# A change to a kernel

A Trainium2 kernel in raw Bass. Each change is traced through the code before it is run; then its result is given, and at the end why.

## The inputs

From the reference program:

~~~python
D_MODEL = 1024
BATCH = 1
SEQ = 256
DEPTH = 1
MEM_LEN = 256
D_CONV = D_MODEL
CONV_KERNEL = 31
D_SHORT = D_MODEL
SHORT_KERNEL = 3
D_POOL = D_MODEL
POOL_WINDOWS = (2, 4, 8, 16)
N_POOL_GROUPS = 4
POOL_GROUP = D_POOL // N_POOL_GROUPS
N_BRANCHES = 3
D_IN_PROJ = 2 * D_CONV + 3 * D_SHORT + D_POOL + N_BRANCHES * D_MODEL
N_XHEADS = 4
XHEAD_DIM = D_MODEL // N_XHEADS
N_EXPERTS = 32
TOP_K = 4
D_EXPERT = D_MODEL
SWIGLU_LIMIT = 7.0
SWIGLU_ALPHA = 1.702
EXPERT_BLOCK = 128
DEEPNORM_ALPHA = float((2 * DEPTH) ** 0.25)
DEEPNORM_BETA = float((8 * DEPTH) ** -0.25)
LN_EPS = 1e-5
DEPTH_2 = 2
HEAD_DIM = 64
N_SB_HEADS = 8
N_MOBA_HEADS = 8
N_ATT_HEADS = N_SB_HEADS + N_MOBA_HEADS
ATT_W = N_ATT_HEADS * HEAD_DIM
SB_QBLOCK = 128
MOBA_BLOCK = 256
MOBA_TOPK = 3
MOBA_QBLOCK = 32
N_RET_HEADS = 4
RET_DK = D_MODEL // N_RET_HEADS
RET_DV = 2 * RET_DK
RET_QK_W = N_RET_HEADS * RET_DK
RET_V_W = N_RET_HEADS * RET_DV
RET_CHUNK = 128
D_FF = -(-8 * D_MODEL // 768) * 256
def setup_inputs(seed=0):
    out = dict(first_inputs(seed))
    for name, value in second_inputs(seed + 1).items():
        if name != "x":
            out[name + "_2"] = value
    return out
def setup_inputs(seed=0):
    import zlib
    import numpy as np
    out = dict(_drawn_inputs(seed))
    spreads = {}
    factors = {'mem_ln_g': 4.962,
     'mem_ln_b': 2.891,
     'ln_a_b': 4.214,
     'b_a_out': 3.791,
     'b_gu': 8.0,
     'b_down': 8.0,
     'ret_gn_2': 2.883}
    for name, (base, spread) in spreads.items():
        noise = np.random.default_rng([zlib.crc32(name.encode()), seed]).standard_normal(out[name].shape)
        drawn = base * np.exp(spread * noise) if base else spread * noise
        out[name] = __import__('jax').numpy.asarray(drawn.astype(out[name].dtype))
    for name, factor in factors.items():
        out[name] = (out[name] * factor).astype(out[name].dtype)
    return out
~~~

## The kernel

This version passes the check below. Parts that the changes do not touch are left out, as marked.

~~~python
from contextlib import ExitStack
import concourse.bass as bass
import numpy as np
from concourse import mybir
F32 = mybir.dt.float32
F32R = mybir.dt.float32r
I32 = mybir.dt.int32
U32 = mybir.dt.uint32
ALU = mybir.AluOpType
ACT = mybir.ActivationFunctionType
AX_X = mybir.AxisListType.X
P = 128
D = 1024
T = 256
DC = D // P
TT = T // P
COLS = 512
RING = 4
HIGHS = 3
ERING = 6
HALF = COLS // 2
# ... lines 22 to 26 left out
NEXP, TOPK = 32, 4
CAP = 64
# ... lines 29 to 37 left out
ADA_SETS = (range(0, 12), range(12, 14), range(14, 16), range(16, 24))
ADA_SUMS = len(ADA_SETS[3])
# ... lines 40 to 44 left out
PARAMS = [("b_in", 72), ("conv_a_w", TAPS_A * DC), ("conv_b_w", TAPS_B * DC), ("mem_ln_g", DC), ("mem_ln_b", DC),
          ("conv_a_b", DC), ("ln_a_g", DC), ("ln_a_b", DC), ("b_a_out", DC), ("pool_scale", DC), ("ln1_g", DC),
          ("ln1_b", DC), ("ln2_g", DC), ("ln2_b", DC), ("c_2", DC),
          ("norm_gains_2", 4 * DC), ("ret_gn_2", 16), ("ada_b_2", 96), ("b_gu", NEXP * 16)]
# ... lines 49 to 53 left out
CONST1 = [("ident", P), ("later", P), ("before", P), ("slot", P), ("band", len(WINDOWS) * BAND), ("router_b", NEXP)]
# ... lines 55 to 73 left out
class Plan:
    def __init__(self):
        self.tiles = []
# ... lines 77 to 81 left out
        self.loaded = [0] * RING
        self.stops = []
        self.shift = 0
    def tile(self, parts):
        t = Tile(parts)
        t.n = len(self.tiles)
        t.slot = (t.n + self.shift) % RING
        self.loaded[t.slot] += 16 * len(parts) - (0 if t.n else 16)
        t.loaded = self.loaded[t.slot]
        self.tiles.append(t)
# ... lines 92 to 94 left out
    def block(self, parts, rows=D, token=False, before_last=None, by_half=False):
# ... lines 96 to 100 left out
        for k0 in range(0, rows, D):
            k1 = min(k0 + D, rows)
# ... lines 103 to 120 left out
        for j, g in enumerate(b.groups):
            last = b.units[-1] if token else b.units[-2 + j]
            self.done[g], self.unit_of[g] = last.done - (1 - j if token else 0), last.n
# ... lines 124 to 136 left out
def build_program(nc, a, consts1, consts2, decay, params, rows, out):
    with ExitStack() as ctx:
# ... lines 139 to 141 left out
        def sem(name):
            if name not in sems:
                sems[name] = ctx.enter_context(nc.semaphore(name))
            return sems[name]
        bank = [ctx.enter_context(nc.psum_tensor(f"bank{i}", [P, 512], F32)) for i in range(4)]
        pair = [ctx.enter_context(nc.psum_tensor(f"pair{i}", [P, 1024], F32)) for i in range(2)]
        bank += [pair[i // 2][:, 512 * (i % 2):512 * (i % 2 + 1)] for i in range(4)]
        heads2 = [p[:, :].rearrange("p (b n) -> p b n", b=2)[:, :, 0:384] for p in reversed(pair)]
        ring = [sb(f"ring{i}", [P, DC, COLS]) for i in range(ERING)]
        slot_bytes = DC * COLS * 4
        ring_at = nc.sbuf_base - ERING * slot_bytes
        def alias(name, shape, offset):
            return nc.alloc_sbuf_tensor_at(name, shape, F32R, offset=offset)
        ring_low = [alias(f"ring_low{i}", [P, DC, COLS], ring_at + i * slot_bytes) for i in range(RING)]
        w_high = [alias(f"w_high{i}", [P, DC, HALF], ring_at + RING * slot_bytes + i * slot_bytes // 2) for i in range(2)]
        w_high.append(sb("w_high2", [P, DC, HALF], F32R))
# ... lines 158 to 163 stand in the diff
        arena_r = alias("arena_r", [P, 9 * DC * T], arena_at)
        a_pad = sb("a_pad", [P, DC, T + TAPS_A - 1])
        cv_pad = sb("cv_pad", [P, DC, T + TAPS_B - 1])
        par = sb("par", [P, NPARAM])
        c1 = sb("c1", [P, NC1])
        ones = sb("ones", [P, P])
        ones_at = sb("ones_at", [P, 32 + ADA_SUMS - 1])
        eps = sb("eps", [P, 3])
        rstd = sb("rstd", [P, T])
        small = sb("small", [P, 64])
        silu_c = sb("silu_c", [P, 32 * DC + ADA_WIDTH - 1])
        rows4 = sb("rows4", [P, ADA_WIDTH])
        mod = sb("mod", [P, 96])
# ... lines 177 to 187 left out
        ident = k1("ident")
# ... lines 189 to 204 left out
        O_SIG, O_GB, O_GC, O_V, O_POOL, O_G = D, 2 * D, 3 * D, 4 * D, 5 * D, 6 * D
# ... lines 206 to 212 left out
        def ada_tiles(n):
            for _ in range(n):
# ... lines 215 to 221 left out
                elif i < ADA_SETS[3].start:
# ... lines 223 to 239 left out
        for i in range(2):
            plan_gate("c", 2 * D, i)
            branch_out["c", i] = Block()
            branch_out["c", i].groups = plan_products(2)
        for i in range(2):
            plan_gate("b", D, i)
# ... lines 246 to 280 left out
        N1, PRODUCTS1, UNITS1 = len(plan.tiles), plan.products, len(plan.units)
# ... lines 282 to 291 left out
        ak.append(plan.block([(qkv_w, D, 512)]))
        av.append(plan.block([(qkv_w, 2 * D, 512)], token=True))
        aq.append(plan.block([(qkv_w, 512, 512)]))
        ak.append(plan.block([(qkv_w, D + 512, 512)]))
# ... lines 296 to 298 left out
        av.append(plan.block([(qkv_w, 2 * D + 512, 512)], token=True))
# ... lines 300 to 324 left out
        turn_h.append(plan.turn())
        rq = [plan.block([(ret_w, 512 * i, 512)]) for i in range(2)]
        rk = [plan.block([(ret_w, D + 512 * i, 512)]) for i in range(2)]
        rv = [plan.block([(ret_w, 2 * D + 512 * i, 512)], token=True) for i in range(4)]
        rg, ret_turn = [], []
        for i in range(RH):
            rg.append(plan.block([(ret_w, 4 * D + 512 * i, 512)]))
            ret_turn.append(plan_products(2))
        ro = [plan.block([(a["ret_w_o_2"][0], 512 * i, 512)], rows=2 * D, token=True, by_half=i == 1) for i in range(2)]
        plan_feed_forward(1)
        plan.stop()
        loaded = [sem(f"loaded{i}") for i in range(RING)]
        evac = [sem(f"evacuated{i}") for i in range(BANKS)]
# ... lines 338 to 344 stand in the diff
        held_loaded = [sem(f"expert_loaded{i}") for i in range(len(flat))]
        steady = first_slots + [RING, RING + 1]
        def taken(e, part):
            return (6 * e + part - 2 if part < RING else 6 * e + part + 4) if not isinstance(e, int) or e else (
                part if part < RING else part + 4)
        first_held = [UNDER, SPARE, RING + 1] + first_slots + [RING, FRONT]
        steady_from = NEXP // 2
        first_tiles = sorted((taken(e, part), e, part) for e in range(steady_from + 1) for part in range(6))
        first_tiles = first_tiles[0:taken(steady_from + 1, 0)]
        places, loads, held_by, extra, step = {}, [0] * len(flat), {}, 0, 0
        for n, e, part in first_tiles:
            while first_held[step % len(first_held)] >= ERING and extra == EXTRA_USES:
                step += 1
            b = first_held[step % len(first_held)]
            step, extra = step + 1, extra + (b >= ERING)
            loads[b] += 1
            places[e, part] = b, loads[b], held_by.get(b)
# ... lines 362 to 373 stand in the diff
                return b, n + behind[b]
            return steady[part], e
        last_slots = first_slots[0:2]
        def at(t):
            return ring[t.slot]
        def ahead(g):
            u = plan.unit_of[g]
            return min([u + HIGHS - 1] + [stop for stop in plan.stops if stop >= u])
        def raw_part(u):
            if u.token:
                return at(u.tile)[:, u.k_in:u.k_in + u.kc, :]
            return at(u.tile)[:, 0:u.kc, u.j * HALF:(u.j + 1) * HALF]
        def low_part(u):
# ... lines 387 to 389 left out
        def high_part(u):
            high = w_high[u.n % HIGHS]
            if u.token:
                return high[:, :, :].rearrange("p c n -> p (c n)").rearrange("p (k n) -> p k n", n=COLS)[:, 0:u.kc, :]
# ... lines 394 to 402 left out
        def row(t):
# ... lines 404 to 408 left out
        xg_s, xgT = cut(e0, 512), cut(e0 + 512, 512).rearrange("p (h c j) -> p h c j", h=2, c=4)
# ... lines 410 to 420 left out
        bdown = cv_pad[:, :, :].rearrange("p c t -> p (c t)")[:, RH * T:RH * T + D]
# ... lines 422 to 429 left out
        MAXIT = T // CAP * NEXP
# ... lines 431 to 467 left out
        ada_sums = beside[:, 0:2 * D].rearrange("p (s n) -> p s n", s=4)
        lent = beside.rearrange("p (k n) -> p k n", k=DC)
        cv_flat = cv_pad[:, :, :].rearrange("p c t -> p (c t)")
        early_sums = [cv_flat[:, RH * T:RH * T + COLS], cv_flat[:, RH * T + COLS:RH * T + 2 * COLS], ada_acc,
                      c2[:, NC2 + 256:NC2 + 256 + COLS], ada_acc]
# ... lines 473 to 480 left out
        row_end = cut(17408, D)
        gate_row, gate_diag = beside[:, 2 * D:3 * D], beside[:, 3 * D:4 * D]
        gated = [cut(DC * T + 512 * i, 512) for i in range(2)]
        junk, sums = cut(DC * T + 1024, D), small[:, 0:4]
# ... lines 485 to 527 left out
        def cols(name):
            return lambda c: pc(name, c)
        n_conv = Norm(conv, sq, conv, cols("ln_a_g"), cols("ln_a_b"), ones, 0)
        def mcol(layer, j):
            return lambda c: mod[:, 48 * layer + DC * j + c:48 * layer + DC * j + c + 1]
        def scol(k):
            return lambda c: gscale[:, DC * k + c:DC * k + c + 1]
        t_mem = Turn(turn_mem, mem_tok, cols("mem_ln_g"), cols("mem_ln_b"), memT)
        t_1 = Turn(turn_1, tokens(8), cols("ln1_g"), cols("ln1_b"), x1T)
        t_2 = Turn(turn_2, tokens(8), cols("ln2_g"), cols("ln2_b"), x2T)
        inv_diag = [k1("before"), k1("slot")]
        t_h = [Turn(turn_h[k], x_tok, scol(k), mcol(k // 2, 3 * (k % 2)), big(6), inv_diag) for k in range(4)]
        def turned_part(t, i, h):
            g = t.block.groups[2 * i + h]
            return g, [(t.dst[:, 4 * h + k, P * i:P * (i + 1)], bank[g % BANKS][:, P * k:P * (k + 1)], 4 * h + k)
                       for k in range(4)]
        block = ctx.enter_context(nc.Block())
# ... lines 545 to 551 stand in the diff
                rows_k, chunks_k = slice(512 * k, 512 * (k + 1)), slice(4 * k, 4 * (k + 1))
                sp.dma_start(xT[:, chunks_k, :],
                             a["xT"][rows_k, :].rearrange("(c p) t -> p c t", p=P)).then_inc(sem(f"x_in{k}"), 16)
                sp.dma_start(ring[plan.tiles[0].slot][:, chunks_k, first_col:first_col + HALF],
                             first[rows_k, :].rearrange("(k p) n -> p k n", p=P)).then_inc(sem(f"first_cols{k}"), 16)
            def load_tile(t):
                if t.n >= RING and not N1 <= t.n < N1 + RING:
                    for name, value in plan.tiles[t.n - RING].freed:
                        sp.wait_ge(sem(name), value)
                for w, at_col, kc in t.parts[0 if t.n else 1:]:
                    if w is None:
                        sp.dma_start(ring[t.slot][:, :, 0:256],
                                     a["pool_w"][0].rearrange("g (k p) n -> p (g k) n", p=P)).then_inc(loaded[t.slot], 16)
                    else:
# ... lines 566 to 574 stand in the diff
                else:
                    sp.dma_start(down_held[b], down_rows(e if row is None else row, part - RING)).then_inc(
                        held_loaded[b], 16)
            first_home = {places[e, part][0]: (e, part) for _, e, part in reversed(first_tiles)
                          if places[e, part][2] is None}
            def first_tile(b):
                e, part = first_home[b]
                expert_tile(e, part, b)
            load_tile(plan.tiles[0])
            sp.dma_start(par[:, :], params).then_inc(sem("par_in"), 16)
            for t in plan.tiles[1:4]:
                load_tile(t)
            sp.dma_start(mem_tok, a["mem"].rearrange("(i p) f -> p i f", p=P)).then_inc(sem("mem_in"), 16)
# ... lines 588 to 594 left out
            for t in plan.tiles[4:N1]:
                if t.n == xv[1].units[0].tile.n + 1:
                    sp.wait_ge(sem("mixed"), 12)
                    sp.dma_start(rows_1, rows[:, 0:2 * D]).then_inc(sem("rows_in"), 16)
# ... lines 599 to 613 left out
                if t.n == xo[1].units[0].tile.n:
# ... lines 615 to 617 left out
                    first_tile(RING + 1)
                    sp.wait_ge(sem("x_scores"), XHEADS)
                    sp.dma_start(rows_2, rows[:, 2 * D:4 * D]).then_inc(sem("rows_in"), 16)
            sp.wait_ge(sem("x_split"), s_attn[2])
            sp.dma_start(rw, a["router_w"][0].rearrange("(k p) e -> p k e", p=P)).then_inc(sem("router_in"), 16)
            sp.dma_start(bdown[0:NEXP, :], a["b_down"][0]).then_inc(sem("router_in"), 16)
            for slot in first_slots:
                for name, value in plan.tiles[last_of[slot]].freed:
                    sp.wait_ge(sem(name), value)
                first_tile(slot)
            sp.wait_ge(sem("mm_done"), xo[1].units[1].done)
            first_tile(RING)
            sp.wait_ge(sem("tok_ready"), TT * (t_2.n + 1))
            first_tile(FRONT)
# ... lines 632 to 648 stand in the diff
                sp.dma_start(down_held[slot][:, 0:part, :],
                             down_rows(NEXP - 1, k)[:, 0:part, :]).then_inc(held_loaded[slot], 16)
            sp.dma_start(down_held[last_slots[1]][:, 2:4, :], down_rows(NEXP - 1, 1)[:, 2:4, :]).then_inc(sem("last_rows"), 16)
            sp.wait_ge(sem("m_gather"), rest + 2)
            sp.dma_start(rows_3, rows[:, 4 * D:6 * D]).then_inc(sem("rows_in"), 16)
            for t in plan.tiles[N1:]:
                if t.n < N1 + RING:
                    k = first_slots.index(t.slot)
                    sp.wait_ge(sem("tiles_taken"), taken(rest + 1, k) + (7 if t.slot in last_slots else 1))
                if t.n == down[1][0].units[0].tile.n:
                    sp.wait_ge(sem("ret_split"), RH)
                    sp.dma_start(row_end, rows[:, 6 * D:7 * D]).then_inc(sem("rows_in"), 16)
                load_tile(t)
# ... lines 662 to 668 left out
        def _(pe):
# ... lines 670 to 678 left out
            def feature(b, x, units=(0, 1, 2, 3, 4, 5), turned=None):
                for u in [b.units[i] for i in units if i < len(b.units)]:
# ... lines 681 to 684 left out
                    if turned and u is b.units[0]:
# ... lines 686 to 716 left out
            def token(b, x, ready=None, units=(0, 1, 2, 3, 4, 5)):
                steps = [(b.units[k], i) for k in units if k < len(b.units) for i in range(TT)]
                if b.by_half and b.units[-1] is steps[-1][0]:
                    a0, a1, b0, b1 = steps[-4:]
                    steps[-4:] = [a0, b0, a1, b1]
                for u, i in steps:
# ... lines 723 to 727 left out
                    for k in range(u.kc):
# ... lines 729 to 731 left out
                        if i == 0 and ready is not None:
                            name, before, chunks = ready
                            pe.wait_ge(sem(name), before + kk // chunks + 1)
# ... lines 735 to 738 left out
            def turn(t, between=None):
                for i in range(TT):
# ... lines 741 to 743 left out
                    for h in range(2):
                        turned = open_group(t.block.groups[2 * i + h])
                        for k in range(4):
# ... lines 747 to 750 left out
                            else:
                                mm = pe.transpose(dst, x, ident)
# ... lines 753 to 768 left out
            def ada_product(i):
                s = [i in members for members in ADA_SETS].index(True)
                j, last = i - ADA_SETS[s].start, i == ADA_SETS[s].stop - 1
                arrived(ada[i])
                for k in range(DC):
                    o, at_col = 32 * (k % 4), 32 * k + ADA_WIDTH - 1 - j
                    mm = pe.matmul(ada_bank[s][o:o + 32, :], silu_c[:, at_col:at_col + 32], at(ada[i])[:, k, :],
                                   start=j == 0 and k < 4, stop=last and k >= 4, skip_group_check=True)
# ... lines 777 to 784 left out
            def ada_rows(h):
                last = h == ADA_SUMS // 4 - 1
                pe.wait_ge(sem("ones_at"), 1)
                pe.wait_ge(sem("ada_sum"), 4 * DC * (h + 1))
                for q in range(4):
                    at_col = ADA_SUMS - 1 - (4 * h + q)
                    mm = pe.matmul(ada_bank[3][32 * q:32 * q + 32, :], ones_at[:, at_col:at_col + 32], ada_sums[:, q, :],
                                   start=h == 0, stop=last, skip_group_check=True)
# ... lines 793 to 872 left out
            def x_turn(h):
                pe.wait_ge(sem("x_prob"), h + 1)
                for j in range(TT):
                    for i in range(TT):
                        mm = pe.transpose(bank[h][:, j * T + i * P:j * T + (i + 1) * P],
                                          half(prob[h])[:, i, j * P:(j + 1) * P], ident)
# ... lines 879 to 902 left out
            def logits(i):
                for g in turn_2.groups[2 * i:2 * i + 2]:
                    wait_evac(pe, g)
                for k in range(DC):
                    mm = pe.matmul(bank[5][:, i * NEXP:(i + 1) * NEXP], x2T[:, k, i * P:(i + 1) * P], rw[:, k, :],
# ... lines 908 to 914 left out
            pe.matmul(bank[3][:, 0:NEXP], k1("before"), mask[:, 0, :], start=True, stop=True)
            pe.matmul(bank[3][:, NEXP:2 * NEXP], ones[:, :], mask[:, 0, :], start=True, stop=False)
            pe.matmul(bank[3][:, NEXP:2 * NEXP], k1("before"), mask[:, 1, :], start=False,
                      stop=True).then_inc(sem("r_pos"), 1)
            pe.matmul(bank[2][:, 0:NEXP], ones[:, :], mask[:, 0, :], start=True, stop=False)
            pe.matmul(bank[2][:, 0:NEXP], ones[:, :], mask[:, 1, :], start=False, stop=True).then_inc(sem("r_totals"), 1)
            def gather(it, first=False):
                pe.wait_ge(sem("m_sel"), it + 1)
                for i in range(TT):
                    if first:
                        pe.wait_ge(sem("h_tok"), i + 1)
                    for o in range(2):
                        mm = pe.matmul(bank[4][64 * o:64 * o + 64, :], Ssel[i],
                                       h_tok[:, i, 512 * o:512 * o + 512], start=i == 0, stop=i == TT - 1)
                mm.then_inc(sem("m_gather"), 1)
# ... lines 930 to 948 stand in the diff
                for b in range(2):
                    pe.wait_ge(sem("m_gus"), it * 2 + (b + 1))
                    fours = gu_s[b].rearrange("p (m j) -> p j m", j=4)
                    for c in range(4):
                        mm = pe.transpose(bank[2 + b][:, c * P:(c + 1) * P], fours[:, c, :], ident)
                    mm.then_inc(sem("m_guturn"), 1)
            def turn_gates(e, dst=bank[5]):
                pe.wait_ge(sem("m_gsel"), e + 1)
# ... lines 957 to 966 stand in the diff
                        for o in range(2):
                            mm = pe.matmul(bank[7][64 * o:64 * o + 64, :], actT[:, k, :],
                                           down_held[b_in][:, j, 512 * o:512 * o + 512], start=k == 0, stop=k == DC - 1)
                    mm.then_inc(sem("tiles_taken"), 1)
            def down_last(e, t):
                s, loads_in = place(e, t)
# ... lines 973 to 979 stand in the diff
                    for o in range(2):
                        mm = pe.matmul(bank[1][64 * o:64 * o + 64, :], last_actT[:, k, :],
                                       down_held[s][:, j, 512 * o:512 * o + 512], start=k == 0, stop=k == DC - 1)
                mm.then_inc(sem("tiles_taken"), 1)
            def scatter(e):
                pe.wait_ge(sem("m_ys"), e + 1)
                pe.wait_ge(sem("m_gt"), e + 1)
                for q in range(4):
                    i, o = q // 2, 64 * (q % 2)
                    pe.matmul(bank[4 + q][:, :], GT[o:o + 64, i * P:(i + 1) * P], y_s[o:o + 64, :], start=True,
                              stop=True).then_inc(sem("m_scatter"), 1)
            def take_expert(it):
                pe.wait_ge(sem("m_xgT"), it + 1)
                expert_gate_up(it, (0, 1))
                pe.wait_ge(sem("m_acc"), it * 4)
                gather(it + 1)
                expert_gate_up(it, (2, 3))
                turn_inputs(it + 1)
            def finish_expert(e):
                turn_gates(e)
                down_proj(e)
# ... lines 1001 to 1007 left out
            expert_gate_up(0, range(RING))
            ada_reduce(0)
            pe.wait_ge(sem("r_gates"), 1)
            for i in range(TT):
                mm = pe.matmul(bank[5][0:NEXP, i * P:(i + 1) * P], gates[:, i, :], ident, start=True, stop=True)
# ... lines 1013 to 1022 left out
            rest = pe.value_load(nrounds[0:1, 1:2], min_val=NEXP - 2, max_val=T // CAP * NEXP - 2)
            def round_of(e):
                take_expert(e + 1)
                finish_expert(e)
                turn_halves(e + 1)
                pe.wait_ge(sem("m_xgT"), e + 3)
                scatter(e)
            for e in range(rounds_out):
                round_of(e)
            with pe.Fori(rounds_out, rest) as e:
                round_of(e)
            pe.wait_ge(sem("m_xgT"), rest + 2)
            expert_gate_up(rest + 1, (0, 1))
            pe.wait_ge(sem("m_acc"), rest * 4 + 4)
# ... lines 1037 to 1048 stand in the diff
            down_last(rest + 1, 1)
            pe.wait_ge(sem("m_acc"), rest * 4 + 8)
            scatter(rest + 1)
            def causal_out(dst, v_cols, probs, n_rows=P):
                pe.matmul(dst[:, 0:T], v_cols(0), probs[:, 0:T], start=True, stop=False)
                return pe.matmul(dst[:, P:T], v_cols(1), probs[:, T:T + P], start=False, stop=True)
            pe.wait_ge(sem("m_acc"), rest * 4 + 10)
            ada_product(12)
            turn(t_h[0], lambda: ada_product(13))
            def head_rows(j):
                return slice(HD * j, HD * j + HD)
            def sb_scores(p):
                wait_evac(pe, aq[0].groups[p // 2])
                wait_evac(pe, ak[0].groups[p // 2])
# ... lines 1063 to 1114 left out
            def soft_turn(m):
# ... lines 1116 to 1120 left out
                for j in range(2):
                    for i in range(3):
                        mm = pe.transpose(heads2[1][:, j, i * P:(i + 1) * P], soft[m % 2][:, j, i * P:(i + 1) * P], ident)
# ... lines 1124 to 1140 left out
            pe.wait_ge(sem("m_acc"), n * (4 * NEXP) + 4)
# ... lines 1142 to 1200 left out
            for b in rq + rk:
                feature(b, s_h[2], turned="h2" if b is rq[0] else None)
# ... lines 1203 to 1220 left out
            def ret_turned(h):
                pe.wait_ge(sem("gn_x"), h + 1)
                for q, g in enumerate(ret_turn[h]):
                    dst = open_group(g)
                    for ch in range(2):
                        for i in range(TT):
                            f = RV * h + P * (2 * q + ch)
                            mm = pe.transpose(dst[:, ch * T + i * P:ch * T + (i + 1) * P], ret_x[:, i, f:f + P], ident)
# ... lines 1229 to 1255 left out
        def _(act):
# ... lines 1257 to 1298 left out
            def sum_squares(i, o=None):
                adds[0] += 1
                act.wait_ge(sem("resid"), adds[0])
                if o is None:
# ... lines 1303 to 1306 left out
                if o == 0:
                    link(nc.scalar.activation(sums[:, i:i + 1], sums[:, i:i + 1], ACT.Identity, scale=1.0 / D,
                                              bias=eps[:, 1:2]))
            def rms_root(i, whole=False):
                stds[0] += 1
                nc.scalar.activation(inv[:, i:i + 1], sums[:, 2 + i:3 + i], ACT.Sqrt, scale=1.0 / D,
# ... lines 1313 to 1368 left out
            def norm_std(n):
# ... lines 1370 to 1372 left out
                nc.scalar.activation(rstd[:, :], bank[5][:, 0:T], ACT.Sqrt, scale=1.0 / D, bias=n.eps).then_inc(sem("ln_std"), 1)
# ... lines 1374 to 1397 left out
            for i, b in enumerate(glu):
                if i >= 2:
                    wait_evac(act, glu[i - 2].groups[1])
                group(b.groups[0], lambda ch, ps: nc.scalar.activation(
                    sg[i % 2][:, ch * T:(ch + 1) * T], ps, ACT.Sigmoid, bias=pc("b_in", O_SIG // P + 2 * i + ch)))
            high_until(units_of(cv[0])[1])
            for i, b in enumerate(cv):
                wait_evac(act, (glu[i + 2] if i < 2 else cv[i - 2]).groups[1])
                group(b.groups[0], lambda ch, ps: nc.scalar.activation(
                    sg[i % 2][:, ch * T:(ch + 1) * T], ps, ACT.Identity, bias=pc("b_in", O_GC // P + 2 * i + ch)))
            high_until(units_of(pi[0])[1])
            for i, b in enumerate(pi):
                for j, g in enumerate(b.groups):
                    group(g, lambda ch, ps: nc.scalar.activation(
                        pool_in[:, 4 * i + 2 * j + ch, :], ps, ACT.Identity,
                        bias=pc("b_in", O_POOL // P + 4 * i + 2 * j + ch)))
# ... lines 1414 to 1419 left out
            def branch_gates(name, k, i, off, dst):
                for j, g in enumerate(branch_gate[name, i].groups):
                    n = 4 * k + 2 * i + j
                    if n >= 2 and name != "a":
                        before = n - 2
                        wait_evac(act, branch_out["cb"[before // 4], before % 4 // 2].groups[before % 2])
                    group(g, lambda ch, ps: nc.scalar.activation(
                        dst[n % len(dst)][:, ch * T:(ch + 1) * T], ps, ACT.Sigmoid,
                        bias=pc("b_in", (O_G + off) // P + 4 * i + 2 * j + ch)))
            branch_gates("c", 0, 0, 2 * D, sg)
            wait_evac_all(act, gb)
            split_high("gate_b")
            branch_gates("c", 0, 1, 2 * D, sg)
            high_until(units_of(branch_gate["b", 0])[1])
            branch_gates("b", 1, 0, D, sg)
            highs_behind([branch_out["b", 0]])
            high_until(units_of(branch_gate["b", 1])[1])
            branch_gates("b", 1, 1, D, sg)
# ... lines 1438 to 1524 left out
            def rows_in(it):
                act.wait_ge(sem("m_gather"), it + 1)
                nc.scalar.activation(xg_s, bank[4][:, :], ACT.Copy).then_inc(sem("m_xg"), 1)
            def inputs_in(it):
                act.wait_ge(sem("m_xturn"), it + 1)
# ... lines 1530 to 1532 left out
            def halves_in(it):
                act.wait_ge(sem("tiles_taken"), taken(it, RING - 1) + 1)
                for b in range(2):
                    nc.scalar.activation(gu_s[b], bank[b][:, :], ACT.Copy).then_inc(sem("m_gus"), 1)
            def sigmoids(it):
                for b in range(2):
                    act.wait_ge(sem("m_gate"), it * 2 + (b + 1))
# ... lines 1540 to 1545 left out
            def outputs_in(e):
                act.wait_ge(sem("tiles_taken"), taken(e, RING + 1) + 1)
# ... lines 1548 to 1552 left out
            nc.scalar.activation(gateT[0:NEXP, :], bank[5][0:NEXP, 0:T], ACT.Copy).then_inc(sem("r_gateT_in"), 1)
# ... lines 1554 to 1558 left out
            rest = act.value_load(nrounds[0:1, 1:2], min_val=NEXP - 2, max_val=T // CAP * NEXP - 2)
            with act.Fori(0, rest) as e:
# ... lines 1561 to 1573 left out
            act.wait_ge(sem("tiles_taken"), taken(rest, RING + 1) + 3)
# ... lines 1575 to 1743 left out
        def _(dve):
# ... lines 1745 to 1765 left out
            def norm_centre(n):
                dve.wait_ge(sem("ln_mean"), n.c)
                V.scalar_tensor_tensor(out=n.src, in0=bcast(bank[4][:, 0:T], DC), scalar=-1.0 / D, in1=n.src, op0=ALU.mult,
# ... lines 1769 to 1832 left out
            def scale_diag(t, i):
                invert(i)
                V.tensor_scalar(t.scale[i], ident, inv[:, i:i + 1], None, ALU.mult).then_inc(sem("tok_ready"), 1)
# ... lines 1836 to 1860 left out
            def add_tokens(t, blocks, op):
                for o, b in enumerate(blocks):
# ... lines 1863 to 1871 left out
                    if t is t_1 and o == 0:
                        early_sum(8)
                if t is t_1:
# ... lines 1875 to 1898 left out
            def affine(i, src, row, dst, scale=None):
                sl = src[:, i, :]
                g, b = row[:, 0:D], row[:, D:2 * D]
                if scale is None:
# ... lines 1903 to 1923 left out
            for i, b in enumerate(glu):
# ... lines 1925 to 1930 left out
                for ch in range(2):
                    ins = V.scalar_tensor_tensor(out=a_pad[:, 2 * i + ch, TAPS_A - 1:],
                                                 in0=bank[g % BANKS][:, ch * T:(ch + 1) * T],
                                                 scalar=pc("b_in", 2 * i + ch),
# ... lines 1935 to 1970 left out
            for i, b in enumerate(cv):
# ... lines 1972 to 1975 left out
                gated_by(b.groups[1], b.groups[0], lambda ch, ps: V.scalar_tensor_tensor(
                    out=cv_pad[:, 2 * i + ch, TAPS_B - 1:], in0=ps, scalar=pc("b_in", O_V // P + 2 * i + ch),
# ... lines 1978 to 1984 left out
            V.tensor_reduce(rows4[:, :], ident.rearrange("p (g i) -> p i g", g=4)[:, 0:ADA_WIDTH, :], AX_X, ALU.add).then_inc(sem("rows4"), 1)
            for i, b in enumerate(gb):
                for j, n in enumerate(units_of(b)):
# ... lines 1988 to 1991 left out
                    for ch in range(2):
                        ins = V.scalar_tensor_tensor(out=gate_b[:, c + ch, :], in0=bank[g % BANKS][:, ch * T:(ch + 1) * T],
                                                     scalar=pc("b_in", O_GB // P + c + ch), in1=conv_b[:, c + ch, :],
# ... lines 1995 to 2111 left out
            def select(it):
                for i in range(TT):
                    ins = V.tensor_scalar(Ssel[i], slot[:, 0:CAP], pos_of[:, i, bass.ds(it, 1)], None, ALU.is_equal)
# ... lines 2115 to 2117 left out
            link(V.tensor_tensor(lg, bank[5][:, 0:2 * NEXP].rearrange("p (i e) -> p i e", i=2),
                                 k1("router_b", NEXP).rearrange("p (o e) -> p o e", o=1).to_broadcast([P, 2, NEXP]),
# ... lines 2120 to 2127 left out
            for k in range(TOPK):
                for i in range(TT):
                    if k == 0:
                        ins = V.tensor_scalar(mask[:, i, :], k1("slot", NEXP), idxf[:, i, 0:1], None, ALU.is_equal)
                    else:
                        ins = V.scalar_tensor_tensor(out=mask[:, i, :], in0=k1("slot", NEXP),
# ... lines 2134 to 2140 left out
            V.tensor_tensor(h_tok[:, 1, :], t_2.src[:, 1, :], rows_2[:, 0:D], ALU.mult).then_inc(sem("h_gain"), 1)
            dve.wait_ge(sem("r_pos"), 1)
            link(V.scalar_tensor_tensor(out=posr, in0=bank[3][:, 0:2 * NEXP].rearrange("p (i e) -> p i e", i=2),
                                        scalar=-FAR, in1=mask, op0=ALU.add, op1=ALU.mult))
            def positions(r):
                return V.tensor_scalar(pos_of[:, :, NEXP * r:NEXP * (r + 1)], posr, FAR - r * CAP, None, ALU.add)
# ... lines 2147 to 2149 left out
            V.tensor_tensor(h_tok[:, 1, :], h_tok[:, 1, :], rows_2[:, D:2 * D], ALU.add).then_inc(sem("h_tok"), 1)
            dve.wait_ge(sem("r_totals"), 1)
            V.tensor_reduce(cmax[:, 0:1], bank[2][:, 0:NEXP], AX_X, ALU.max).then_inc(sem("r_count"), 1)
# ... lines 2153 to 2162 left out
            for r in range(T // CAP):
                V.tensor_copy(gate_of[:, :, NEXP * r:NEXP * (r + 1)], gates)
# ... lines 2165 to 2170 left out
            link(V.tensor_scalar(over[:, 1:2], over[:, 0:1], float(NEXP), -2.0, ALU.mult, ALU.add))
# ... lines 2172 to 2182 left out
            def select_gated(it):
                for i in range(TT):
                    ins = V.tensor_scalar(Gsel[i], slot, pos_of[:, i, bass.ds(it, 1)], gate_of[:, i, bass.ds(it, 1)],
                                          ALU.is_equal, ALU.mult)
                ins.then_inc(sem("m_gsel"), 1)
            def activate(it, b, dst=actT):
# ... lines 2189 to 2191 left out
                e = it % NEXP
                bias = par[:, bass.ds(e * 16 + (PCOL["b_gu"] + 8 * b), 8)].rearrange(
                    "p (c o) -> p c o", o=1).to_broadcast([P, 8, CAP])
                dve.wait_ge(sem("m_guturn"), it * 2 + (b + 1))
                V.tensor_tensor(tv, bank[2 + b][:, :].rearrange("p (c j) -> p c j", c=8), bias,
                                ALU.add).then_inc(sem("m_vec"), 1)
                dve.wait_ge(sem("m_vec"), it * 6 + (3 * b + 1))
                V.tensor_scalar(gate, gate, LIMIT, None, ALU.min).then_inc(sem("m_gate"), 1)
                V.tensor_scalar(up, up, LIMIT, -LIMIT, ALU.min, ALU.max).then_inc(sem("m_vec"), 1)
                dve.wait_ge(sem("m_vec"), it * 6 + (3 * b + 2))
                dve.wait_ge(sem("m_gate"), it * 2 + (b + 1))
                V.scalar_tensor_tensor(out=up, in0=up, scalar=1.0, in1=gate, op0=ALU.add,
                                       op1=ALU.mult).then_inc(sem("m_vec"), 1)
                dve.wait_ge(sem("m_vec"), it * 6 + (3 * b + 3))
                dve.wait_ge(sem("m_sig"), it * 2 + (b + 1))
# ... lines 2207 to 2216 left out
            rest = dve.value_load(nrounds[0:1, 1:2], min_val=NEXP - 2, max_val=T // CAP * NEXP - 2)
            with dve.Fori(0, rest) as e:
# ... lines 2219 to 2237 left out
            g3, b3 = rows_3[:, 0:D], rows_3[:, D:2 * D]
# ... lines 2239 to 2256 left out
            def gate_diags(n, layer, j, name):
# ... lines 2258 to 2261 left out
                for c in range(DC):
                    ins = V.tensor_scalar(gate_diag[:, c * P:(c + 1) * P], ident, mcol(layer, j)(c), None, ALU.mult)
# ... lines 2264 to 2384 left out
            def add_gated(n, blocks, then, last=False):
                for o, b in enumerate(blocks):
                    for i, g in enumerate(b.groups):
# ... lines 2388 to 2393 left out
                        if o and i and not last:
# ... lines 2395 to 2398 left out
                if last:
# ... lines 2400 to 2516 left out
        def _(pool):
# ... lines 2518 to 2522 left out
            for rows in (slice(NEXP, 2 * NEXP), slice(2 * NEXP, P)):
                G.memset(bdown[rows, :], 0.0)
                G.memset(gateT[rows, :], 0.0).then_inc(sem("rest_zero"), 1)
def _columns(v):
    return np.ascontiguousarray(np.asarray(v).reshape(-1, P).T)
def _windows(w):
    s, t = np.arange(P)[:, None], np.arange(P)[None, :]
    inside = (s <= t) & (s > t - w)
    later = s > P + np.arange(WINDOWS[-1])[None, :] - w
    return np.concatenate([inside / np.minimum(t + 1, w) - (s == t), inside / w - (s == t), later / w], axis=1)
def _constants():
    i = np.arange(P)
    t = np.arange(T)
    one = {
        "ident": np.eye(P),
        "later": (i[:, None] > i[None, :]),
        "before": (i[:, None] < i[None, :]),
        "slot": np.tile(np.arange(CAP), (P, 2)),
        "band": np.concatenate([_windows(w) for w in WINDOWS], axis=1),
    }
    def angles(d, rows):
        inv = np.float32(10000.0) ** (-np.arange(0, d, 2, dtype=np.float32) / np.float32(d))
        return (t.astype(np.float32)[None, :] * inv[rows][:, None]).astype(np.float32)
    ret, rope = angles(XD, i), angles(HD, i % (HD // 2))
    swap = np.zeros((P, P))
# ... lines 2548 to 2552 left out
    two = {
        "ret_cos": np.cos(ret), "ret_sin": np.sin(ret), "rope_cos": np.cos(rope), "rope_sin": np.sin(rope),
        "swap": swap, "strict": (i[:, None] < i[None, :]), "causal": np.where(i[None, :] <= i[:, None], 0.0, NEG),
    }
    diff = t[None, :] - i[:, None]
    gamma = np.log(1.0 - 2.0 ** (-5.0 - np.arange(RH)))
    decay = [np.where(diff >= 0, np.exp(g * np.maximum(diff, 0)), 0.0) * XD ** -0.5 for g in gamma]
    return one, two, np.concatenate(decay, axis=1).astype(np.float32)
WEIGHTS = ["w_in", "w_a_out", "w_b_out", "pool_w", "w_mix_out", "w_xq", "w_xk", "w_xv", "w_xo", "router_w", "w_gu",
           "w_down", "b_down", "ada_w_2", "att_w_qkv_2", "att_w_o_2", "ret_w_in_2", "ret_w_o_2",
           "ffn_w_gate_up_2", "ffn_w_down_2"]
def kernel(**inputs):
    from concourse import bacc
    from concourse.bass_utils import run_bass_kernel_spmd
    arrays = {name: np.ascontiguousarray(inputs[name]) for name in WEIGHTS}
    arrays["xT"] = np.ascontiguousarray(np.asarray(inputs["x"])[0].T)
    arrays["x"], arrays["mem"] = (np.ascontiguousarray(np.asarray(inputs[name])[0]) for name in ("x", "mem"))
# ... lines 2570 to 2576 stand in the diff
    arrays["consts1"] = np.concatenate([one[name] for name, _ in CONST1], axis=1).astype(np.float32)
    arrays["consts2"] = np.concatenate([two[name] for name, _ in CONST2], axis=1).astype(np.float32)
    arrays["decay"] = decay
    nc = bacc.Bacc("TRN2", target_bir_lowering=False, num_devices=1, dynamic_dma_scratch_size=512)
    aps = {name: nc.dram_tensor(name, v.shape, mybir.dt.from_np(v.dtype), kind="ExternalInput").ap()
           for name, v in arrays.items()}
    out = nc.dram_tensor("out", (T, D), F32, kind="ExternalOutput").ap()
    build_program(nc, aps, aps["consts1"], aps["consts2"], aps["decay"], aps["params"], aps["rows"], out)
    r = run_bass_kernel_spmd(nc, [arrays], core_ids=[0])
    return np.ascontiguousarray(r.results[0]["out"])[None]
~~~

## The check

Each version is built for the chip and then run in the instruction-level simulator with its race detector on. The run must end, and the outputs must be finite and agree with the reference within bounds. A version can fail by a data race, a semaphore race, a deadlock, NaN or inf, wrong values, a read of memory that it has not written, or a refusal by the build. The simulator fills memory that was never written with NaN and refuses most reads of bytes that still belong to an earlier tile. The race detector takes semaphore waits and drains, with what follows from them, as order. Queue order serves between TensorE's matmuls and transposes, except in the row-tile case below; on another engine it does not order a compute instruction's write after an earlier compute instruction's read, whatever the distance. It also counts as data races, when nothing orders them, two engines on one PSUM bank and 32-partition quadrant, reads included; two matmuls from different row tiles of one tiling mode into one bank and quadrant; and two Pool instructions in which different Q7 cores both read or both write the same 16 partitions, the cores being counted from each operand's start partition. A wait on an engine's compute instruction covers its earlier compute instructions. Most reads of SBUF or PSUM bytes last written under another tensor's name are refused, padding included.

## Change 1, to the kernel above

~~~diff
--- before.py
+++ after.py
@@ -158,6 +158,8 @@
         router_f = nc.alloc_sbuf_tensor_at("router_f", [P, DC * HALF], F32, offset=nc.sbuf_base - DC * HALF * 4)
         x_high, x_low = (alias(n, [P, DC, T], ring_at + (RING + 1) * slot_bytes + i * slot_bytes // 2)
                          for i, n in enumerate(("x_high", "x_low")))
+        wide = [nc.alloc_sbuf_tensor_at(f"wide{i}", [P, 2 * DC * COLS], F32, offset=ring_at + 2 * i * slot_bytes)
+                for i in range(ERING // 2)]
         spare = sb("spare", [P, 2, 2 * D])
         arena = sb("arena", [P, 9 * DC * T])
         arena_at = nc.sbuf_base - 9 * DC * T * 4
@@ -338,7 +340,7 @@
         last_of = {plan.tiles[n].slot: n for n in range(N1)}
         first_slots = sorted(last_of, key=last_of.get)
         SPARE, UNDER, FRONT = ERING, ERING + 1, ERING + 2
-        flat = [ring[k][:, :, :].rearrange("p c n -> p (c n)") for k in range(ERING)]
+        flat = [wide[k // 2][:, DC * COLS * (k % 2):DC * COLS * (k % 2 + 1)] for k in range(ERING)]
         flat += [spare[:, :, :].rearrange("p j n -> p (j n)"), arena[:, 6 * DC * T:8 * DC * T], arena[:, 0:2 * DC * T]]
         gu_held = [f.rearrange("p (k n) -> p k n", k=2) for f in flat]
         down_held = [f.rearrange("p (k n) -> p k n", k=4) for f in flat]
@@ -362,12 +364,16 @@
             held_by[b] = n
         def is_steady(e, part):
             return places[e, part][0] == steady[part] and taken(e, part) - places[e, part][2] == 6
-        rounds_out = min(e for e in range(steady_from) if all(
+        rounds_out = 1 + min(e for e in range(steady_from) if all(
             is_steady(m, part) for m in range(e + 2, steady_from) for part in range(RING)) and all(
             is_steady(m, part) for m in range(e + 1, steady_from) for part in (RING, RING + 1)))
         behind = [0] * len(flat)
-        for part, b in enumerate(steady):
-            behind[b] = steady_from - 1 - places[steady_from - 1, part][1]
+        for part in range(0, 6, 2):
+            behind[steady[part]] = steady_from - 1 - places[steady_from - 1, part][1]
+        def is_wide(e, part):
+            return e > rounds_out - part // RING
+        halves_held = [len([1 for (e, part), place in places.items() if place[0] == b and not is_wide(e, part)])
+                       for b in range(ERING)]
         def place(e, part):
             if isinstance(e, int):
                 b, n = places[e, part][0:2]
@@ -545,7 +551,7 @@
         @block.sync
         def _(sp):
             first, first_col, _ = plan.tiles[0].parts[0]
-            for b in steady:
+            for b in steady[0::2]:
                 if behind[b]:
                     sp.sem_inc(held_loaded[b], 16 * behind[b])
             for k in range(2):
@@ -566,9 +572,18 @@
                         sp.dma_start(ring[t.slot][:, 0:kc, at_col:at_col + w.shape[1]],
                                      w.rearrange("(k p) n -> p k n", p=P)).then_inc(loaded[t.slot], 16)
             def gu_rows(e, k):
-                return a["w_gu"][0][e, 2 * P * k:2 * P * (k + 1), :].rearrange("(p k) n -> p k n", p=P)
+                rows_e = a["w_gu"][0][e, COLS * (k // 2):COLS * (k // 2 + 1), :].rearrange("(p k) n -> p k n", p=P)
+                return rows_e[:, 2 * (k % 2):2 * (k % 2) + 2, :]
             def down_rows(e, k):
-                return a["w_down"][0][e, 4 * P * k:4 * P * (k + 1), :].rearrange("(p k) n -> p k n", p=P)
+                return a["w_down"][0][e, :, :].rearrange("(p k) n -> p k n", p=P)[:, 4 * k:4 * k + 4, :]
+            def wide_tile(e, part, row=None):
+                row = e if row is None else row
+                if part < RING:
+                    w = a["w_gu"][0][row, COLS * (part // 2):COLS * (part // 2 + 1), :]
+                else:
+                    w = a["w_down"][0][row, :, :]
+                sp.dma_start(wide[steady[part] // 2][:, :], w.rearrange("(p k) n -> p (k n)", p=P)).then_inc(
+                    held_loaded[steady[part]], 16)
             def expert_tile(e, part, b, row=None):
                 if part < RING:
                     sp.dma_start(gu_held[b], gu_rows(e if row is None else row, part)).then_inc(held_loaded[b], 16)
@@ -632,17 +647,28 @@
             for n, e, part in first_tiles:
                 b, _, before = places[e, part]
                 if before is not None and n < taken(rounds_out + 2, 0):
-                    sp.wait_ge(sem("tiles_taken"), before + 1)
-                    expert_tile(e, part, b)
+                    if not is_wide(e, part):
+                        sp.wait_ge(sem("tiles_taken"), before + 1)
+                        expert_tile(e, part, b)
+                    elif part % 2:
+                        sp.wait_ge(sem("tiles_taken"), before + 1)
+                        wide_tile(e, part - 1)
             sp.wait_ge(sem("rounds_ready"), 1)
             rest = sp.value_load(nrounds[0:1, 1:2], min_val=NEXP - 2, max_val=T // CAP * NEXP - 2)
-            with sp.Fori(rounds_out, rest) as e:
-                for part in range(RING):
-                    sp.wait_ge(sem("tiles_taken"), taken(e + 2, part) - 5)
-                    expert_tile(e + 2, part, steady[part], (e + 2) % NEXP)
-                for part in (RING, RING + 1):
-                    sp.wait_ge(sem("tiles_taken"), taken(e + 1, part) - 5)
-                    expert_tile(e + 1, part, steady[part], (e + 1) % NEXP)
+            with sp.Fori(rounds_out + 1, rest) as e:
+                for part in (0, 2):
+                    sp.wait_ge(sem("tiles_taken"), taken(e + 1, part) - 4)
+                    wide_tile(e + 1, part, (e + 1) % NEXP)
+                sp.wait_ge(sem("tiles_taken"), taken(e, RING) - 4)
+                wide_tile(e, RING, e % NEXP)
+            sp.wait_ge(sem("tiles_taken"), taken(rest + 1, 0) - 4)
+            wide_tile(rest + 1, 0, NEXP - 1)
+            for part in (2, 3):
+                sp.wait_ge(sem("tiles_taken"), taken(rest + 1, part) - 5)
+                expert_tile(rest + 1, part, steady[part], NEXP - 1)
+            for part in (RING, RING + 1):
+                sp.wait_ge(sem("tiles_taken"), taken(rest, part) - 5)
+                expert_tile(rest, part, steady[part], NEXP - 2)
             for k, slot in enumerate(last_slots):
                 sp.wait_ge(sem("tiles_taken"), taken(rest + 1, k) + 1)
                 part = 4 - 2 * k
@@ -930,19 +956,25 @@
             def turn_inputs(it):
                 pe.wait_ge(sem("m_xg"), it + 1)
                 for c in range(4):
-                    pairs_of = xg_s[:, 2 * P * (c // 2):2 * P * (c // 2 + 1)].rearrange("p (m j) -> p j m", j=2)
-                    mm = pe.transpose(bank[6][:, c * P:(c + 1) * P], pairs_of[:, c % 2, :], ident)
+                    fours_of = xg_s.rearrange("p (m j) -> p j m", j=4)
+                    mm = pe.transpose(bank[6][:, c * P:(c + 1) * P], fours_of[:, c, :], ident)
                 mm.then_inc(sem("m_xturn"), 1)
-            def expert_gate_up(it, tiles):
+            def tile_landed(it, part, last):
+                b_in, loads_in = place(it, part)
+                if isinstance(it, int) or part % 2 == 0:
+                    pe.wait_ge(held_loaded[b_in], loads_in * 16)
+                elif last:
+                    pe.wait_ge(held_loaded[b_in], 16 * (halves_held[b_in] + 1))
+                return b_in
+            def expert_gate_up(it, tiles, last=False):
                 for n in tiles:
-                    b_in, loads_in = place(it, n)
-                    pe.wait_ge(held_loaded[b_in], loads_in * 16)
+                    b_in = tile_landed(it, n, last)
                     for j in range(2):
                         k = 2 * n + j
                         for b in range(2):
                             for o in range(2):
                                 mm = pe.matmul(bank[b][64 * o:64 * o + 64, :], xgT[:, k // 4, k % 4, :],
-                                               gu_held[b_in][:, j, D * o + 512 * b:D * o + 512 * b + 512],
+                                               gu_held[b_in][:, j, D * o:D * (o + 1)].rearrange("p (m q c) -> p q m c", q=2, c=4)[:, b, :, :],
                                                start=k == 0, stop=k == DC - 1)
                     mm.then_inc(sem("tiles_taken"), 1)
             def turn_halves(it):
@@ -957,10 +989,9 @@
                 for i in range(TT):
                     mm = pe.transpose(dst[:, i * P:(i + 1) * P], Gsel[i], ident)
                 mm.then_inc(sem("m_gturn"), 1)
-            def down_proj(e, tiles=(0, 1)):
+            def down_proj(e, tiles=(0, 1), last=False):
                 for t in tiles:
-                    b_in, loads_in = place(e, RING + t)
-                    pe.wait_ge(held_loaded[b_in], loads_in * 16)
+                    b_in = tile_landed(e, RING + t, last)
                     pe.wait_ge(sem("m_act"), e * 2 + (1 + t))
                     for j in range(4):
                         k = 4 * t + j
@@ -973,7 +1004,7 @@
                 pe.wait_ge(sem("m_act"), e * 2 + (1 + t))
                 for j in range(4):
                     if j == 0:
-                        pe.wait_ge(held_loaded[s], (loads_in + 1) * 16)
+                        pe.wait_ge(held_loaded[s], (halves_held[s] + 1) * 16 if t else (loads_in + 1) * 16)
                     elif t and j == 2:
                         pe.wait_ge(sem("last_rows"), 16)
                     k = 4 * t + j
@@ -1037,12 +1068,12 @@
             pe.wait_ge(sem("rest_zero"), 2)
             for q in range(4):
                 bias_rows(q)
-            expert_gate_up(rest + 1, (2, 3))
+            expert_gate_up(rest + 1, (2, 3), True)
             pe.wait_ge(sem("b_acc"), 4)
             turn_gates(rest)
-            down_proj(rest, (0,))
+            down_proj(rest, (0,), True)
             turn_halves(rest + 1)
-            down_proj(rest, (1,))
+            down_proj(rest, (1,), True)
             turn_gates(rest + 1, bank[0])
             down_last(rest + 1, 0)
             scatter(rest)
@@ -2570,7 +2601,7 @@
     arrays["rows"] = np.ascontiguousarray(np.tile(
         np.concatenate([np.asarray(inputs[name]).reshape(-1) for name in ROWS]), (P, 1)))
     cols = {name: _columns(inputs[name]) for name, _ in PARAMS if name != "b_gu"}
-    cols["b_gu"] = np.asarray(inputs["b_gu"])[0].reshape(NEXP, 2, 2, P, 4).transpose(3, 0, 2, 4, 1).reshape(P, -1)
+    cols["b_gu"] = np.asarray(inputs["b_gu"])[0].reshape(NEXP, 2, P, 2, 4).transpose(2, 0, 3, 4, 1).reshape(P, -1)
     arrays["params"] = np.ascontiguousarray(np.concatenate([cols[name] for name, _ in PARAMS], axis=1))
     one, two, decay = _constants()
     one["router_b"] = np.repeat(np.asarray(inputs["router_b"]), P, axis=0)
~~~

### Trace

1. Inventory, in diff order.
- Three `wide` tensors alias ring slots 0-1, 2-3 and 4-5 (8192 floats each). `flat[0..5]` become their halves.
- `rounds_out` grows by one; `behind` is set only for steady parts 0, 2, 4. `is_wide` and `halves_held` are new.
- `sem_inc` covers only `steady[0::2]`.
- `gu_rows`, `down_rows`: new row interleave. `wide_tile` loads a pair of tiles and increments the even part's `held_loaded`.
- The preload loop and the SP `Fori` use pair loads, followed by a printed tail.
- PE: `turn_inputs` uses stride 4, `tile_landed` is new, the gate/up moving operand is strided, and the `down_proj` and `down_last` waits change. Calls after the loop pass `True`.
- `b_gu` host layout changes.

2. Names and space. `ring_at + 2*i*slot_bytes` stays inside the six ring slots, so no space is added. Expert loads write `gu_held`/`down_held` (views of `wide`) or `wide` itself, and PE reads the same views, so the names agree. Projection tiles are written and read as `ring[t.slot]`, reloaded after the experts.

3. Byte layout of a pair. In `wide_tile` for gate/up, partition p gets rows 4p..4p+3 of a 512-row block, 4*2048 = 8192 floats. The even half holds 4p, 4p+1 and the odd half 4p+2, 4p+3. `gu_rows` takes `2*(k%2)` to +2 of the same grouping, so half loads match. Down: rows 8p..8p+7 times 1024 is 8192, halves 4k..4k+3; `down_rows` agrees. One partition run is 32 KiB, with 128 partitions outermost.

4. Is the contraction order right? Tile n, j has k = 2n+j and weight row 512*(k//4) + 4p + k%4. `turn_inputs` transposes columns 4m+c of each 512 half into chunk c, and xgT is indexed `[k//4, k%4]`. For k=6: half 1, c=2, row 512+4p+2; tile 3, j=0 holds 4p+2. They match. The copy's lines are left out, but its shape (h c j) does not change.

5. Output order. The moving view `"p (m q c) -> p q m c"` at q=b selects columns 8m+4b+c, count 128*4 = 512 per bank. `fours` then takes 4m+c, so partition m, chunk c is feature 8m+4b+c. Down k = 4t+j reads row 8p+k, with t=b. Equal. The bias: index 1024o+8m+4q+c, reshaped (E,2,P,2,4) and transposed (2,0,3,4,1), gives P,E,q,c,o; `activate` reads `e*16 + 8*b` with eight columns (c,o), matching bank columns c*128+64o. Correct.

6. Is the 3D moving operand legal? It is one partition dim plus [8,128],[1,4] into 512 fp32 columns of one bank, within the moving limit of 512. Its partition step is one row. Output is [64,512] against [128,4]; whether the builder compares shapes or only counts is not printed. The Trainium skill does not say.

7. Preload boundary. Let R be the new `rounds_out`. `taken(e,part)` is 6e+part-2 for gate/up and 6e+part+4 for down. Preload stops below taken(R+2,0) = 6R+10, covering gate/up to R+1 and down to R. The loop starts at e=R+1 with gate/up R+2 and down R+1. No gap. The min condition for R-1 demands steady gate/up from R+1 and steady down from R; `is_wide` is true exactly from those on. The `==6` distance holds for both halves.

8. Wide waits. Preload: at the odd part `before+1` = taken(e,odd)-5, which also covers the even predecessor, one lower. In the loop: `taken(e+1,0)-4` = taken(e,1)+1; `taken(e+1,2)-4` = taken(e,3)+1; `taken(e,RING)-4` = taken(e-1,5)+1. Each frees both halves. These counts, 6e, 6e+2 and 6e+4, ascend, and PE reaches them before needing what SP loads next. No cycle shows.

9. Does PE ever wait on an odd slot that a wide load skipped? With int e it takes gate/up up to R (`round_of(R-1)` calls `take_expert(R)`) and down up to R-1, all half loads. Odd slots carry no `behind`, so n*16 is exact. From `Fori(rounds_out, rest)` on, the index is a register: even parts wait 16*e, odd parts wait on nothing, and the pair's DMA completes through the even semaphore.

10. Even counts. `behind` makes expert 15's load number 15; each wide load adds 16, so expert e gives 16e. Middle trip e=20: gate/up 21 waits 336, its own load's completion.

11. Tail. The loop's last trip rest-1 loads gate/up rest and down rest-1. Then come wide (rest+1,0), halves (rest+1,2),(rest+1,3) and halves (rest,4),(rest,5). PE parts 0 and 2 wait 16*(rest+1), both met. Part 1 waits on nothing and is under the wide load. Part 3 with `last` waits halves_held+1: all half loads of that slot plus one. Down rest: part 4 waits 16*rest, part 5 halves_held+1. Correct.

12. `down_last`. Slot steady[0] waits (rest+2)*16: gate/up rest+1 plus the final load. Slot steady[1] had its gate/up in the wide load, so the final half load is halves_held+1, as written; `last_rows` guards chunks 2-3. Overwrites follow `taken(rest+1,k)+1`.

13. Do odd-slot counts include unperformed loads? `halves_held` drops every wide entry, and places past 6R+10 are all wide. The minimum of rest is 30 and R stays at most 16, so the loop runs at least once.

14. Is the pairing physically true? `wide[steady[part] // 2]` needs first_slots[0] even and the next slot beside it. That order comes from N1 and `plan.shift`, and the planner lines are left out. An odd start would put weights into the wrong slots. The printed lines do not settle this, so it remains the main open risk.

15. Later reuse. Tiles N1.. wait taken(rest+1,k)+1, or +7 for the last slots, both after PE's reads of each slot. Since PE waited for the wide load before reading, DMA write against DMA write is ordered too.

16. Weighing. Layout, counts and the tail close. The riskiest new access is PE's read of an odd half without its own wait; the even-part wait in `tile_landed` closes it. Remaining doubts are slot parity and the operand shape. The forecast is a pass.

Verdict before the run: it passes the check (chance of passing: 77 in 100).

### Result

The version passed the check. It also gave the right result on a Trainium2 chip.

## Why change 1 passed

A near version read memory that it had not written, or went out of bounds:

~~~text
RuntimeError: Attempt to read data for sbuf tensor ring2 (id: 8) accessed memory that's potentially conflicting with
  - wide1_59 (line 161, 
~~~

From that version to this one:

~~~diff
--- before.py
+++ after.py
@@ -341,5 +341,5 @@
         first_slots = sorted(last_of, key=last_of.get)
         SPARE, UNDER, FRONT = ERING, ERING + 1, ERING + 2
-        flat = [ring[k][:, :, :].rearrange("p c n -> p (c n)") for k in range(ERING)]
+        flat = [wide[k // 2][:, DC * COLS * (k % 2):DC * COLS * (k % 2 + 1)] for k in range(ERING)]
         flat += [spare[:, :, :].rearrange("p j n -> p (j n)"), arena[:, 6 * DC * T:8 * DC * T], arena[:, 0:2 * DC * T]]
         gu_held = [f.rearrange("p (k n) -> p k n", k=2) for f in flat]
~~~

A pair load writes two ring slots in one DMA: `wide_tile` stores to `wide[steady[part] // 2][:, :]`, while the PE reads each half through `gu_held` or `down_held`. The checker refuses most reads of bytes last written under another tensor's name. What keeps this right is `flat = [wide[k // 2][:, DC * COLS * (k % 2):...]`, which makes half loads and matmul operands for the six ring slots use `wide`, as the pair loads already do.

The near version differs only there: its `flat` was built from `ring[k]`. Its message says a read of `ring2` conflicts with `wide1`, whose offset `ring_at + 2 * i * slot_bytes` covers slots 2 and 3. The refused read is likely an expert matmul after a pair load; the message does not name the instruction. The rule comes from the check; the bytes are the same either way.

Order is held separately. An odd half usually has no wait of its own. The even half's wait in `tile_landed` covers the whole pair, since one DMA fills both. In the tail, the half loads of parts 3 and 5 are covered by `halves_held[b_in] + 1`, and those of parts 2 and 4 by the even parts' usual counts.

The layout is also consistent: pair rows `"(p k) n -> p (k n)"`, the stride-4 `fours_of`, the `q=2, c=4` weight view and the `b_gu` transpose agree.

The trace in hindsight. The forecast was right. Step 2 decided it by matching writer and reader names, though "(views of `wide`)" fits only six of the nine `flat` entries; the others are `spare` and two `arena` ranges. Step 1's "Calls after the loop pass `True`" is too wide: `expert_gate_up(rest + 1, (0, 1))` follows the loop and does not pass it. Step 9's "odd parts wait on nothing", said of everything from the `Fori` on, is false in the tail: with `last` True, parts 3 and 5 wait for `16 * (halves_held[b_in] + 1)`, as step 11 says. The other counts recompute, among them 6R+10, the waits 6e, 6e+2 and 6e+4, and 336. Steps 6 and 14 left open the strided operand's shape and the slot pairing, the latter resting on left-out planner lines; the pass and the correct chip result settle both for this kernel.

To carry over. When one DMA starts filling two slots through a new alias, check that every later reader and partial loader of those bytes uses that alias, until they are reloaded and read under another name, and that each half without its own wait sits behind a wait on the load that fills it.
